# A change to a kernel

A Trainium2 kernel in raw Bass. Each change is traced through the code before it is run; then its result is given, and at the end why.

## The inputs

From the reference program:

~~~python
D_MODEL = 1024
BATCH = 1
SEQ = 512
DEPTH = 1
HEAD_DIM = 64
GRID_W = 64
NA_HEADS = 8
NA_WIN_ROWS = 8
NA_WIN_COLS = 16
NA_QCOL_BLOCK = 16
NA_KCOL_BLOCK = NA_QCOL_BLOCK + NA_WIN_COLS
DIL_CONFIGS = ((128, 1), (512, 4), (2048, 16))
DIL_HEADS_PER_GROUP = 4
DIL_N_GROUPS = len(DIL_CONFIGS)
DIL_QBLOCK = 64
ROT_DIM = HEAD_DIM // 4
ROPE_THETA = 500000.0
NA_WIDTH = NA_HEADS * HEAD_DIM
DIL_WIDTH = DIL_N_GROUPS * DIL_HEADS_PER_GROUP * HEAD_DIM
DIL_OUT_WIDTH = DIL_HEADS_PER_GROUP * HEAD_DIM
IN_WIDTH = 3 * NA_WIDTH + 3 * DIL_WIDTH + 2 * D_MODEL
PEER_HEADS = 8
PEER_NKEYS = 128
PEER_NEXPERTS = PEER_NKEYS * PEER_NKEYS
PEER_QDIM = 256
PEER_TOPK = 16
PEER_CHUNK = 256
PLE_DIM = 256
RMS_EPS = 1e-6
DEPTH_2 = 2
CHUNK = 64
N_EVEN = (DEPTH_2 + 1) // 2
N_ODD = DEPTH_2 // 2
DIFF_HEADS = 4
DIFF_HEAD_DIM = 64
DIFF_V_DIM = 2 * DIFF_HEAD_DIM
DIFF_WIDTH = DIFF_HEADS * DIFF_V_DIM
Q_BLOCK = 128
POOL_WINDOWS = (2, 4, 8, 16)
POOL_GROUPS = len(POOL_WINDOWS)
def setup_inputs(seed=0):
    out = dict(first_inputs(seed))
    for name, value in second_inputs(seed + 1).items():
        if name != "x":
            out[name + "_2"] = value
    return out
def setup_inputs(seed=0):
    import zlib
    import numpy as np
    out = dict(_drawn_inputs(seed))
    spreads = {}
    factors = {'qk_norm_dil': 2.931,
     'norm_ple': 3.419,
     'norm_final_2': 8.08,
     'ab_lambda_2': 3.387,
     'ab_subln_2': 5.201,
     'gla_b_gk_2': 3.288,
     'gla_norm_2': 27.522,
     'norm_ffn_2': 3.887}
    for name, (base, spread) in spreads.items():
        noise = np.random.default_rng([zlib.crc32(name.encode()), seed]).standard_normal(out[name].shape)
        drawn = base * np.exp(spread * noise) if base else spread * noise
        out[name] = jnp.asarray(drawn.astype(out[name].dtype))
    for name, factor in factors.items():
        out[name] = (out[name] * factor).astype(out[name].dtype)
    return out
~~~

## The kernel

This version passes the check below. Parts that the changes do not touch are left out, as marked.

~~~python
from contextlib import ExitStack
import concourse.bass as bass
from concourse import mybir
import numpy as np
F32 = mybir.dt.float32
F32R = mybir.dt.float32r
U32 = mybir.dt.uint32
I32 = mybir.dt.int32
ACT = mybir.ActivationFunctionType
ALU = mybir.AluOpType
AX = mybir.AxisListType
P = 128
T = 512
D = 1024
DC = D // P
TT = T // P
EPS = 1e-6
HD = 64
RING = 4
# ... lines 20 to 30 left out
PH, NK, TOPK = 8, 128, 16
GB = 64
TD = T - P
# ... lines 34 to 40 stand in the diff
NCH = T // CH
LEVELS = (64, 32, 16, 8, 4, 2, 1)
# ... lines 43 to 49 left out
T_GATE = 30
T_OUT = 54
T_QUERY = 62
T_U = 78
T_V = T_U + 128
T_PLE = T_V + 128
T_AB = T_PLE + 10
T_ABO = T_AB + 16
T_F0 = T_ABO + 8
T_GLA = T_F0 + 64
# ... lines 60 to 68 stand in the diff
W_AB = W_PLE + 10
W_F0 = W_AB + 24
# ... lines 71 to 105 left out
M_ID, M_D, M_256, M_128, M_64, M_ROT = range(6)
# ... lines 107 to 109 left out
def rounded(n):
    return n + 1 - sum(w <= n for w in WHOLE)
# ... lines 112 to 131 left out
def constants():
# ... lines 133 to 166 left out
    iota = np.broadcast_to(np.arange(P, dtype=f), (P, P)).copy()
# ... lines 168 to 179 left out
def program(nc, a, out, gates):
    with ExitStack() as ctx:
        sems = {}
        def S(name):
            if name not in sems:
                sems[name] = ctx.enter_context(nc.semaphore(name))
            return sems[name]
        def sb(name, shape, dt=F32):
            return ctx.enter_context(nc.sbuf_tensor("s_" + name, shape, dt))
        placed = [0]
        def over(base, words, shape, dt):
            placed[0] += 1
            return nc.alloc_sbuf_tensor_at(f"s_over{placed[0]}", shape, dt, offset=base + 4 * words)
# ... lines 193 to 196 left out
        ring = sb("ring", [P, RING, DC, P])
        rhigh = sb("rhigh", [P, RING, DC, P], F32R)
        ARENA = 55 * T
# ... lines 200 to 202 left out
        sq_at = nc.sbuf_base
        sq = sb("sq", [P, 2, T])
        std = sb("std", [P, 2, T])
        rstd_at = nc.sbuf_base
        rstd = sb("rstd", [P, 2, T])
        sq_sum = rstd[:, 1, :]
        r_row = rstd[:, 0, :]
        r0, eps_v = rstd[:, 0, :], rstd[:, 1, :]
# ... lines 211 to 220 stand in the diff
                return sb12[:, 0, 2 * c + e, u:u + 1], sb12[:, 1, 2 * c + e, u:u + 1]
            if s < NA0:
                j, c = divmod(s - 8, 2)
                return sa[:, 0, 2 * c + e, j:j + 1], sa[:, 1, 2 * c + e, j:j + 1]
            return st1[:, s % 2, e:e + 1], st1[:, s % 2, 4 + e:5 + e]
        def mat(n):
            return mats[:, n, :]
        def col(c):
            return small[:, c:c + 1]
        class Area:
            def __init__(self, at=0):
                self.at = at
            def take(self, *dims, dt=F32):
                size = int(np.prod(dims))
                if dt is F32R:
                    v = over(arena_at, self.at, [P, *dims], dt)
                    self.at += size
                    return v[tuple(slice(None) for _ in range(len(dims) + 1))]
                v = arena[:, self.at:self.at + size]
                self.at += size
                assert self.at <= ARENA, self.at
                if dt is not F32:
                    v = v.bitcast(dt)
                if len(dims) == 1:
                    return v
                names = "abcd"[:len(dims)]
                left = " ".join(names)
                return v.rearrange(f"p ({left}) -> p {left}", **dict(zip(names[1:], dims[1:])))
# ... lines 249 to 273 left out
        A.at = at_work
# ... lines 275 to 284 left out
        A.at = at_work + 6 * T
# ... lines 286 to 292 left out
        mS = Area(0).take(2, DC, T, dt=F32R)
        B = Area(2 * DC * T)
# ... lines 295 to 298 left out
        shares = nc.dram_tensor("shares", (8, T), F32, kind="Internal").ap()
# ... lines 300 to 312 stand in the diff
        sbk = C2.take(8, P)
# ... lines 314 to 320 stand in the diff
        tix = C.take(8, 16, dt=U32)
        tixf = C.take(8, 16)
# ... lines 323 to 351 stand in the diff
        et = E.take(2, T)
        F = Area()
# ... lines 354 to 399 left out
        def _(sp):
# ... lines 401 to 404 left out
            def tile(n, src):
                if n >= RING:
                    sp.wait_ge(S("tile_done"), n - RING + 1)
                sp.dma_start(ring[:, n % RING, :, :], src).then_inc(S(f"w{n % RING}"), 16)
            def tiles(n0, n1, src0):
                for n in range(n0, n1):
                    tile(n, a["w"][src0 + n - n0])
# ... lines 412 to 485 left out
            for e in range(2):
                for n in range(2):
                    for c in range(2):
# ... lines 489 to 495 stand in the diff
            tiles(T_QUERY + RING, T_QUERY + 6, T_QUERY + RING)
            root_out(1, 2)
            root_in(1)
            tiles(T_QUERY + 6, T_U, T_QUERY + 6)
            def act_in(k, n):
                sp.dma_start(va_in[:, k % 4, 0:TD], acts[bass.ds(n, 1), :, 0:TD].rearrange("n p t -> p (n t)"))\
                    .then_inc(S(f"a_in{k % 4}"), 16)
                sp.dma_start(gtile[:, k % 4, 0:TD], gtab[bass.ds(n, 1)].rearrange("n p t -> p (n t)"))\
                    .then_inc(S(f"a_in{k % 4}"), 16)
            def act_out(k):
                sp.wait_ge(S("e_read"), k + 1)
                sp.dma_start(acts[k], ua[:, k % 4, :]).then_inc(S(f"a_out{k % 4}"), 16)
            def down(layer, g, c):
                return a["w2"][layer, 8 * g:8 * g + 8, :, c, :].rearrange("k p o -> p k o")
            for k in range(NK):
# ... lines 511 to 534 stand in the diff
                sp.dma_start(ring[:, n % RING, :, :], a["ev"][bass.ds(g * 16 + r, 1)].rearrange("n e c o -> e (n c) o"))\
                    .then_inc(S(f"w{n % RING}"), 16)
# ... lines 537 to 542 stand in the diff
                sp.wait_ge(S("e_raw"), r + 5)
                act_in(r, 8 + r)
            with sp.Fori(0, 7) as g:
                for r in range(16):
                    out_tile(g, r + 4)
                    sp.wait_ge(S("e_raw"), g * 16 + (r + 9))
                    act_in(r, g * 16 + (r + 12))
            sp.dma_start(pT, a["pT"]).then_inc(S("masks_in"), 16)
            for r in range(12):
                n = 116 + r
                tile(T_V + n, a["ev"][n] if n < LAST else a["ev"][LAST:, :, n - LAST, :].rearrange("k p o -> p k o"))
                if r < 4:
                    sp.wait_ge(S("e_raw"), 121 + r)
# ... lines 556 to 564 left out
            for i in range(4, 16):
                tile(T_AB + i, a["w"][W_AB + AB_ORDER[i]])
                if i == 5:
                    sp.wait_ge(S("s_copied"), 8)
# ... lines 569 to 578 left out
            sp.dma_start(gkw, a["gkw"]).then_inc(S("tables_in"), 16)
            sp.dma_start(gku[0:16, :], a["gku"]).then_inc(S("tables_in"), 16)
            sp.dma_start(scan, a["c_scan"]).then_inc(S("tables_in"), 16)
# ... lines 582 to 594 left out
        def _(gp):
            def split(s, n, g=0, step=0):
                gp.wait_ge(S("w_high"), g * step + rounded(n))
                gp.tensor_tensor(rlow[:, s, :, :], ring[:, s, :, :], rhigh[:, s, :, :].bitcast(F32),
                                 ALU.subtract).then_inc(S("w_split"), 1)
            def splits(n0, n1):
                turns = (n1 - n0) // RING
                if turns > 1:
                    with gp.Fori(0, turns) as g:
                        for n in range(n0, n0 + RING):
                            split(n % RING, n, g, RING)
                    n0 += turns * RING
                for n in range(n0, n1):
                    split(n % RING, n)
            def keep(n):
# ... lines 610 to 615 stand in the diff
            gp.wait_ge(S("w_high"), 1)
            gp.tensor_tensor(rlow[:, 0, 4:8, :], ring[:, 0, 4:8, :], rhigh[:, 0, 4:8, :].bitcast(F32),
                             ALU.subtract).then_inc(S("w_split"), 1)
# ... lines 619 to 625 left out
            for i in range(20):
                v = sq[:, i % 2, :]
                gp.wait_ge(S("qk_sq"), i + 1)
                gp.tensor_tensor(v, v, eps_v, ALU.add).then_inc(S("qk_eps"), 1)
                if i >= 1:
                    square_low(i - 1)
                splits(RING - 1 + i, RING + i)
            square_low(19)
            splits(RING + 19, T_GATE)
# ... lines 635 to 641 stand in the diff
                gp.indirect_dma_start(vrow[j % VR], None, rows,
                                      bass.IndirectOffsetOnAxis(ap=s_row[:, j:j + 1], axis=0))\
                    .then_inc(S(f"vrow{j // 2 % (VR // 2)}"), 16)
            def pick_act(j):
                if j % 16 == 0 and j >= 32:
                    gp.wait_ge(S("sp_mul"), j // 16 - 1)
# ... lines 648 to 659 stand in the diff
                pick_act(i)
            gp.wait_ge(S("tile_done"), T_V)
# ... lines 662 to 665 left out
            for r in range(RING, NK):
                picks = list(range(acts_picked(r - 1), acts_picked(r)))
# ... lines 668 to 673 left out
            gp.wait_ge(S("w_split"), T_PLE)
# ... lines 675 to 680 left out
            for gi in range(4):
                gp.wait_ge(S("d_copied"), 4 + gi + 1)
                src = du[:, gi, :]
                gp.wait_ge(S("rstd_done"), 4)
                gp.tensor_tensor(src, src, r_row, ALU.mult).then_inc(S("pool_a"), 1)
                n += 1
                gp.wait_ge(S("pool_a"), n)
                for lvl in range(gi + 1):
# ... lines 689 to 691 left out
                    gp.tensor_tensor(d2[:, w:T], src[:, w:T], src[:, 0:T - w], ALU.add).then_inc(S("pool_a"), 1)
                    n += 1
                    gp.wait_ge(S("pool_a"), n)
                    src = d2
                gp.tensor_tensor(src, src, poolc[:, gi, :], ALU.mult).then_inc(S("pool_b"), 1)
                gp.wait_ge(S("pool_b"), gi + 1)
                gp.tensor_tensor(du[:, gi, :], src, du[:, gi, :], ALU.subtract).then_inc(S("pooled"), 1)
# ... lines 699 to 715 left out
        def _(pe):
            mm = pe.matmul
# ... lines 718 to 939 left out
            for i in range(PH + 1):
# ... lines 941 to 949 left out
                if i >= 1:
                    s = i - 1
                    if s == 0:
                        pe.wait_ge(S("tables_in"), 64)
                    pe.wait_ge(S("q_copied"), 2 * s + 2)
                    if s >= 2:
                        pe.wait_ge(S("s_copied"), s - 1)
# ... lines 957 to 962 left out
            def up(n, e, g=0, step=0, h=hS):
                pe.wait_ge(S("w_split"), g * step + (n + 1))
                if e >= 4:
                    pe.wait_ge(S("e_read"), g * step + (e - 3))
                for c in range(DC):
                    m = three(pb[:, e % 4, :], rhigh[:, n % RING, c, :], rlow[:, n % RING, c, :], h[:, 0, c, :],
                              h[:, 1, c, :], c == 0, c == DC - 1)
                m.then_inc(S("tile_done"), 1)
            def down(n, e, x, half, g=0, step=0):
                c = (x - X_MIX) % 8
                pe.wait_ge(S("w_split"), g * step + (n + 1))
# ... lines 974 to 976 left out
                for k in range(8):
                    m = three(pb[:, 4 + c % 4, :], rhigh[:, n % RING, k, :], rlow[:, n % RING, k, :],
                              actS[:, half, 0, k, :], actS[:, half, 1, k, :], k == 0, k == 7)
# ... lines 980 to 1008 stand in the diff
                pe.wait_ge(S("w_split"), g * step + (n + 1))
                pe.wait_ge(S("e_act"), g * step + (k + 1))
                for c in (4, 5, 6, 7, 0, 1, 2, 3):
                    if k == 0 and c == 0 and not step:
                        pe.wait_ge(S("e_read"), NK)
                    m = three(pb[:, c, 0:TD], rhigh[:, n % RING, c, :], rlow[:, n % RING, c, :],
                              actE[:, k % NA, 0, :], actE[:, k % NA, 1, :], k == 0 and not step, False)
                m.then_inc(S("tile_done"), 1)
            def rows_turned(c):
                for y in s_sum:
                    mm(pb[:, c, TD:T], y[:, c * P:(c + 1) * P], mat(M_ID), start=False, stop=False)
            def last_experts(c):
                n = T_V + LAST + c
                pe.wait_ge(S("w_split"), n + 1)
                pe.wait_ge(S("e_act"), NK)
                for k in range(DC):
# ... lines 1025 to 1031 stand in the diff
                for k in range(16, 32):
                    expert(k, g, 16)
            for k in range(112, LAST):
                expert(k)
            pe.wait_ge(S("sp_fma"), NK)
# ... lines 1037 to 1062 left out
            def diff_value(n, bank, chunks=range(DC)):
# ... lines 1064 to 1068 left out
                if n % TT == TT - 1:
                    pe.wait_ge(S("dv_done"), n + 1)
                    pe.sem_inc(S("tile_done"), 2)
# ... lines 1072 to 1168 left out
            def last_down(n, x):
                w = slot(n)
                pe.wait_ge(S("x_upd"), x - 3)
                def part(h, chunks):
# ... lines 1173 to 1329 left out
        def _(sc):
# ... lines 1331 to 1340 left out
            def part(s, count):
# ... lines 1342 to 1377 left out
            for i in range(22):
# ... lines 1379 to 1383 left out
                if i >= 2:
# ... lines 1385 to 1389 left out
                    sc.activation(std[:, j % 2, :], pb[:, 2 + j % 2, :], ACT.Sqrt,
                                  scale=64.0 if query else 1.0).then_inc(S("qk_std"), 1)
# ... lines 1392 to 1439 left out
            def first_between(i):
                if i < 2:
                    value(18 + i)
                if i == NA0 + 8:
                    sc.wait_ge(S("dil_stat"), 3)
                    sc.activation(e12, e12, ACT.Exp).then_inc(S("dil_stat"), 1)
# ... lines 1446 to 1449 left out
            for c in range(6):
                sc.activation(cat_high[:, c, :], cat[:, c, :], ACT.Copy).then_inc(S("cat_rounded"), 1)
            for o in range(DC + 1):
                if o < DC:
                    for e in range(2):
                        parts(T_GATE + 3 * o + e + 3)
# ... lines 1456 to 1460 left out
            for o in range(DC):
# ... lines 1462 to 1467 stand in the diff
                        parts(T_QUERY + 2 * i + half + 3)
                        sc.wait_ge(S("tile_done"), T_QUERY + 2 * i + half + 1)
                        if i >= 2:
                            sc.wait_ge(S("s_done"), i - 1)
                        sc.activation(qh[:, i % 2, half, :], pb[:, (0, 6)[i % 2] + half, :], ACT.Copy)\
# ... lines 1473 to 1478 left out
                if i >= 1:
# ... lines 1480 to 1482 left out
                    for t in range(TT):
# ... lines 1484 to 1489 stand in the diff
                if k >= 4:
                    sc.wait_ge(S(f"a_out{k % 4}"), 16 * (k // 4))
                sc.activation(ua[:, k % 4, :], pb[:, k % 4, :], ACT.Gelu).then_inc(S("e_read"), 1)
            def act_high(e, half, k, g=0, step=0):
                sc.wait_ge(S("e_raw"), g * step + (e + 1))
                sc.activation(actS[:, half, 0, k, :], std[:, k % 2, :], ACT.Copy).then_inc(S("e_high"), 1)
            def gated_high(k, g=0, step=0):
                sc.wait_ge(S("e_raw"), g * step + (k + 1))
# ... lines 1498 to 1538 stand in the diff
            with sc.Fori(0, 6) as g:
                for r in range(8, 24):
                    m = T_V + r + 3
                    part(m % RING, g * 64 + 16 * (m // RING + 1))
                    gated_high(8 + r, g, 16)
            made[0] = T_V + 107
# ... lines 1545 to 1555 left out
            def hidden(t0, e0, k_next, x_next):
                for i, (kind, j) in enumerate(ffn_tiles()):
# ... lines 1558 to 1568 left out
                    sc.activation(std[:, j % 2, :], ga[:, j % 2, :], ACT.Square).then_inc(S("e_raw"), 1)
# ... lines 1570 to 1586 left out
            def diff_value(n, bank):
                sc.wait_ge(S("dv_done"), n + 1)
                h = n // TT * 2 * P
                sc.activation(dv[:, n % TT, h:h + 2 * P], pb[:, bank, 0:2 * P], ACT.Identity,
                              scale=r_col[:, n % TT:n % TT + 1]).then_inc(S("d_copied"), 1)
# ... lines 1592 to 1624 left out
            def root():
                sc.wait_ge(S("do_sq"), 16)
                sc.activation(st3[:, 0:16], st3[:, 0:16], ACT.Sqrt, bias=col(C_EPS + 2),
                              scale=1.0 / (P * (1.0 - LAM_INIT) ** 2)).then_inc(S("do_std"), 1)
# ... lines 1629 to 1665 left out
            def lin_value(n):
# ... lines 1667 to 1670 left out
                sc.activation(lv[:, n % TT, h:h + 2 * P], pb[:, 4 + (n + 1) % 4, 0:2 * P], ACT.Identity,
                              scale=r_col[:, n % TT:n % TT + 1]).then_inc(S("lv_copied"), 1)
# ... lines 1673 to 1725 left out
            for c in range(NCH):
                src = pb[:, c % 2 * 6:c % 2 * 6 + 2, :].rearrange("p b (v i) -> p (b v) i", i=CH)
# ... lines 1728 to 1750 left out
        def _(ve):
# ... lines 1752 to 1875 left out
            def flat(v):
# ... lines 1877 to 1924 left out
            def merge(o, to):
# ... lines 1926 to 1928 left out
                for e in range(2):
                    ve.wait_ge(S("tile_done"), T_GATE + 3 * o + e + 1)
                    ve.tensor_tensor(sig[:, o % 2, e, :], pb[:, b0 + e, :], r0, ALU.mult).then_inc(S("g_scaled"), 1)
                ve.wait_ge(S("tile_done"), T_GATE + 3 * o + 3)
# ... lines 1933 to 1951 left out
            split(H_UP,
# ... lines 1953 to 1958 stand in the diff
                if i >= 1:
                    ve.wait_ge(S("tk_step"), 4 * i)
# ... lines 1961 to 1975 stand in the diff
                m.then_inc(S("tk_step"), 1)
                ve.tensor_tensor(cand.rearrange("p t (a b) -> p t a b", b=16),
# ... lines 1978 to 1983 stand in the diff
                ve.tensor_copy(tixf, tix).then_inc(S("tk_step"), 1)
                ve.wait_ge(S("tk_step"), 4 * i + 3)
                for t in range(TT):
                    m = ve.max(score[:, t, i, 0:8], cand[:, t, :])
                m.then_inc(S("tk_max"), 1)
                ve.wait_ge(S("tk_max"), 4 * i + 3)
                for t in range(TT):
# ... lines 1991 to 1996 stand in the diff
                m.then_inc(S("tk_max"), 1)
                ve.wait_ge(S("tk_max"), 4 * i + 4)
# ... lines 1999 to 2005 stand in the diff
                ve.tensor_copy(pabf, pab).then_inc(S("pick_step"), 1)
                ve.wait_ge(S("pick_step"), 6 * i + 4)
                if i >= 1:
                    ve.wait_ge(S("sel_done"), 2 * i)
                for e in range(2):
# ... lines 2011 to 2016 stand in the diff
                    m = ve.tensor_tensor(v, v, tixf[:, 4 * e:4 * e + 4, :].unsqueeze(2)
# ... lines 2018 to 2078 stand in the diff
                                 ALU.subtract).then_inc(S("e_act"), 1)
            def gated_low(k):
# ... lines 2081 to 2090 stand in the diff
                    ve.wait_ge(S("e_act"), g * 16 + (e - 1))
                ve.tensor_tensor(std[:, e % 2, 0:TD], va_in[:, e % 4, 0:TD], gtile[:, e % 4, 0:TD], ALU.mult)\
                    .then_inc(S("e_raw"), 1)
            def add_down(n, x, g=0, step=0):
# ... lines 2095 to 2111 stand in the diff
                    ve.wait_ge(S(f"s_act{j // 16 % 2}"), 256 * (j // 32 + 1))
                    ve.tensor_tensor(s_act[:, at], s_act[:, at], s_mul[:, at], ALU.mult).then_inc(S("sp_mul"), 1)
                    ve.wait_ge(S("sp_mul"), j // 16 + 1)
                y = s_sum[j % 2]
# ... lines 2116 to 2118 left out
                    ve.tensor_scalar(y, vrow[j % VR], s_act[:, j:j + 1], None, ALU.mult).then_inc(S("sp_fma"), 1)
                else:
# ... lines 2121 to 2133 stand in the diff
                if 1 <= r < NK - 3:
                    weight_low(T_V + r + 3)
                if r + 8 < NK:
# ... lines 2137 to 2141 left out
                if r >= LAST:
                    ve.wait_ge(S("tile_done"), T_V + r + 1)
# ... lines 2144 to 2149 left out
            for o in range(DC):
# ... lines 2151 to 2156 left out
                ve.tensor_tensor(xT[:, o, :], xT[:, o, :], et[:, o % 2, :], ALU.add).then_inc(S("x_upd"), 1)
# ... lines 2158 to 2170 left out
            ve.tensor_tensor(lam[:, 4:5], lam[:, 3:4], lam[:, 2:3], ALU.subtract).then_inc(S("own_step"), 1)
            ve.wait_ge(S("own_step"), 53)
            ve.tensor_scalar(lam[:, 5:6], lam[:, 4:5], -LAM_INIT, None, ALU.add).then_inc(S("own_step"), 1)
# ... lines 2174 to 2412 left out
def kernel(x, p, norm_mix, w_in, qk_norm_na, na_rel_bias, qk_norm_dil, w_branch_na, w_branch_dil, w_out,
# ... lines 2414 to 2418 left out
    def tiles(w, k=DC):
        w = np.asarray(w)
        return w.reshape(k, P, w.shape[1] // P, P).transpose(2, 1, 0, 3)
# ... lines 2422 to 2427 left out
    gates = np.stack([w_in0[30:38], w_in0[38:46], branches], 1).reshape(24, P, DC, P)
# ... lines 2429 to 2452 left out
    at = np.arange(P)
# ... lines 2454 to 2478 left out
    gate_table = nc.dram_tensor("gates", (T // GB, NK, NK, GB), F32, kind="Internal").ap()
# ... lines 2480 to 2483 left out
~~~

## The check

Each version is built for the chip and then run in the instruction-level simulator with its race detector on. The run must end, and the outputs must be finite and agree with the reference within bounds. A version can fail by a data race, a semaphore race, a deadlock, NaN or inf, wrong values, a read of memory that it has not written, or a refusal by the build. The simulator fills memory that was never written with NaN and refuses most reads of bytes that still belong to an earlier tile.

## Change 1, to the kernel above

~~~diff
--- before.py
+++ after.py
@@ -34,7 +34,7 @@
 VR = 12
 NA = 16
 LAST = NK - DC
-G_PART = [0, 32, 48, 64, 80, 96, 112, NK]
+ZW, ZN, ZQ = 256, 8, 24
 SP0, SP1 = 8, 118
 LAM_INIT = 0.8 - 0.6 * 1.0
 CH = P
@@ -60,9 +60,8 @@
 T_GLO = T_GLA + 24
 T_F1 = T_GLO + 8
 T_END = T_F1 + 64
-U_TOP = 36
-U_GATE = TD // 8
-U_REST = U_TOP + U_GATE
+U_LOW = T_U + 2
+LOWS_1, LOWS = 4, 8
 W_QKNA, W_QKD = 0, 8
 W_VA, W_VD12 = 20, 24
 W_PLE = T_U
@@ -211,10 +210,9 @@
         mats = sb("mats", [P, 6, P])
         small = sb("small", [P, C_END])
         r_col = sb("r_col", [P, 8])
+        zero = sb("zero", [P, ZW])
         pb = ctx.enter_context(nc.psum_tensor("pb", [P, 8, 512], F32))
         rlow = over(ring_at, 0, [P, RING, DC, P], F32R)
-        def table_part(j, e):
-            return pb[:, 4 + 2 * j:6 + 2 * j, :].rearrange("p b (t e i) -> p e i (b t)", t=2, e=2)[:, e]
         def first_stat(s, e):
             if s < 8:
                 u, c = divmod(s, 2)
@@ -300,13 +298,14 @@
         acts = nc.dram_tensor("acts", (NK, P, T), F32, kind="Internal").ap()
         acts1 = acts.rearrange("n p (t one) -> (n p t) one", one=1)
         rows = a["ev"].rearrange("n e c o -> (n e) (c o)")
-        gtab = gates.rearrange("b n p t -> (b n p t)")[0:NK * NK * TD].rearrange("(n p t) -> n p t", p=NK, t=TD)
+        gflat = gates.rearrange("b n p t -> (b n p t)")[0:NK * NK * TD]
+        gtab = gflat.rearrange("(n p t) -> n p t", p=NK, t=TD)
+        gate1 = gflat.rearrange("(n one) -> n one", one=1)
+        gzero = gflat.rearrange("(q p n c) -> q p n c", q=ZQ, p=P, c=ZW)
         actS = Area().take(2, 2, 8, T, dt=F32R)
         actE = Area().take(NA, 2, TD, dt=F32R)
         ga = Area(2 * 2 * 8 * T).take(2, T)
         pT = Area(2 * 2 * 8 * T + 2 * T).take(2, T)
-        C = Area()
-        gbuf = C.take(2, P, GB)
         C2 = Area()
         qh = C2.take(2, 2, T)
         ssb = C2.take(PH, 8, P)
@@ -314,7 +313,8 @@
         cand = C2.take(4, 256)
         cand2 = C2.take(4, 256)
         oneh = C2.take(2, 64, 16)
-        assert C2.at <= 2 * P * GB
+        C = Area(2 * P * GB)
+        assert C2.at <= C.at
         keys = C.take(2, P)
         iota = C.take(P)
         top = C.take(8, 16)
@@ -323,29 +323,28 @@
         pos = C.take(64, dt=U32)
         pab = C.take(2, 64, dt=U32)
         pabf = C.take(2, 64)
-        choice = C.take(2, TT, P)
+        choice = C.take(2, TT, 16)
         score = C.take(TT, PH, TOPK)
-        gsum = C.take(TT * PH)
-        at_ch = C.at
-        chT = C.take(3, T)
-        g_high = C.take(T, dt=F32R)
-        g_ratio = C.take(T)
-        oh1 = C.take(16, 2, P, dt=F32R)
-        oh2 = [over(at, 0, [P, 8, P], F32R) for at in (sq_at, rstd_at)]
-        at_ua = C.at
-        ua = C.take(4, T)
+        gsum = C.take(TT)
+        chosen = C.take(TT, P)
+        g_at = C.take(TT - 1, P, dt=U32)
+        g_atf = C.take(TT - 1, 16)
+        gneg = C.take(2, TT, 16)
+        tok = C.take(TT)
         s_row = C.take(P, dt=U32)
         s_el = C.take(P, dt=U32)
         s_act = C.take(P)
-        s_tok = C.take(1)
+        at_ch = ARENA - 2 * DC * T
+        assert C.at <= at_ch
         s_mul = score[:, TT - 1, :, :].rearrange("p h k -> p (h k)")
         C.at = at_ch
         va_in = C.take(4, T)
         gtile = C.take(4, T)
         vrow = [Area(NA * 2 * TD + 1024 * i).take(1024) for i in range(4)] + [C.take(1024) for i in range(2)] +\
             [over(hs_at, 1024 * i, [P, 1024], F32)[:, :] for i in range(6)]
-        C.at = at_ua
-        s_sum = [Area(2 * P * GB).take(1024), C.take(1024)]
+        at_ua = C.at
+        ua = C.take(4, T)
+        s_sum = [Area(2 * P * GB).take(1024), Area(at_ua).take(1024)]
         hF = Area(ARENA - 2 * DC * T).take(2, DC, T, dt=F32R)
         E = Area()
         esig = E.take(2, T)
@@ -489,7 +488,12 @@
                         q = 4 * n + 2 * c + e
                         sp.dma_start(g_row[e * HD:(e + 1) * HD, n, c, :],
                                      shares[q:q + 1, :].to_broadcast([HD, T])).then_inc(S("st_moved"), 16)
-            tiles(T_GATE + RING, T_QUERY + RING, T_GATE + RING)
+            sp.wait_ge(S("zeroed"), 1)
+            for q in range(ZQ):
+                tile(T_GATE + RING + q, a["w"][T_GATE + RING + q])
+                sp.dma_start(gzero[q], zero[:, :].unsqueeze(1).to_broadcast([P, NK * NK * TD // (ZQ * P * ZW), ZW]))\
+                    .then_inc(S("table_zero"), 16)
+            tiles(T_GATE + RING + ZQ, T_QUERY + RING, T_GATE + RING + ZQ)
             sp.wait_ge(S("x_upd"), X_MIX)
             sp.dma_start(keys, a["keys"]).then_inc(S("tables_in"), 16)
             sp.dma_start(iota, a["c_iota"]).then_inc(S("tables_in"), 16)
@@ -511,24 +515,11 @@
                 tile(T_U + k, a["eu"][k])
                 if k >= 4:
                     act_out(k - 4)
-                b, r = divmod(k - 4 - U_TOP, 8)
-                part = (r + 1) % 8
-                b -= part > 0
-                if part < 7 and 0 <= b < TD // GB:
-                    i0, i1 = G_PART[part:part + 2]
-                    sp.wait_ge(S("gb_copied"), (b + 1) * (GB // 4))
-                    sp.dma_start(gtab[i0:i1, :, b * GB:(b + 1) * GB].rearrange("n p t -> p n t"), gbuf[:, b % 2, i0:i1, :])\
-                        .then_inc(S(f"gates_out{b % 2}"), 16)
-                if k == U_REST + 13:
-                    for e in range(2):
-                        sp.wait_ge(S(f"gates_out{e}"), 7 * 8 * (TD // GB))
-                    for e in range(4):
-                        sp.wait_ge(S(f"a_out{e}"), 32)
-                        act_in(e, e)
-                if 114 <= k < 118:
-                    j = k - 110
-                    sp.wait_ge(S("e_raw"), j - 3)
-                    act_in(j, j)
+            for t in range(TT - 1):
+                sp.wait_ge(S(f"g_put{t}"), 16 * PH * TOPK)
+            for e in range(4):
+                sp.wait_ge(S(f"a_out{e}"), 32)
+                act_in(e, e)
             def out_tile(g, r):
                 n = T_V + r
                 sp.wait_ge(S("tile_done"), g * 16 + (n - RING + 1))
@@ -537,6 +528,8 @@
             for r in range(4):
                 tile(T_V + r, a["ev"][r])
                 act_out(124 + r)
+                sp.wait_ge(S("e_raw"), r + 1)
+                act_in(4 + r, 4 + r)
             for e in range(4):
                 sp.wait_ge(S(f"a_out{e}"), 16 * 32)
             for r in range(4):
@@ -610,6 +603,7 @@
                 gp.wait_ge(S(f"w{n % RING}"), 16 * (n // RING + 1))
                 gp.wait_ge(S("w_split"), n)
                 gp.sem_inc(S("w_split"), 1)
+            gp.memset(zero[:, :], 0.0).then_inc(S("zeroed"), 1)
             gp.wait_ge(S("half_high"), 1)
             gp.tensor_tensor(rlow[:, 0, 0:4, :], ring[:, 0, 0:4, :], rhigh[:, 0, 0:4, :].bitcast(F32),
                              ALU.subtract).then_inc(S("half_split"), 1)
@@ -635,7 +629,18 @@
             for o in range(DC):
                 splits(T_GATE + 3 * o, T_GATE + 3 * o + 3)
             splits(T_OUT, T_QUERY)
-            splits(T_QUERY, T_U + 120)
+            splits(T_QUERY, U_LOW)
+            gp.wait_ge(S("table_zero"), 16 * ZQ)
+            for h in range(PH):
+                gp.wait_ge(S("gate_done"), h + 1)
+                for t in range(TT - 1):
+                    if h >= 1:
+                        gp.wait_ge(S(f"g_put{t}"), 16 * TOPK * h)
+                    for k in range(TOPK):
+                        n = h * TOPK + k
+                        gp.indirect_dma_start(gate1, bass.IndirectOffsetOnAxis(ap=g_at[:, t, n:n + 1], axis=0),
+                                              score[:, t, h, k:k + 1], None, compute_op=ALU.add)\
+                            .then_inc(S(f"g_put{t}"), 16)
             def fetch_row(j):
                 if j >= VR:
                     gp.wait_ge(S("sp_fma"), j - VR + 1)
@@ -648,12 +653,9 @@
                 gp.indirect_dma_start(s_act[:, j:j + 1], None, acts1,
                                       bass.IndirectOffsetOnAxis(ap=s_el[:, j:j + 1], axis=0))\
                     .then_inc(S(f"s_act{j // 16 % 2}"), 16)
-            gp.wait_ge(S("gate_sum"), 13)
-            for e in range(2):
-                gp.wait_ge(S(f"gates_out{e}"), 7 * 8 * (TD // GB))
+            gp.wait_ge(S("s_listed"), 4)
             for j in range(6):
                 fetch_row(j)
-            splits(T_U + 120, T_V + RING)
             for e in range(4):
                 gp.wait_ge(S(f"a_out{e}"), 16 * 32)
             for i in range(4):
@@ -980,29 +982,7 @@
                 m.then_inc(S("tile_done"), 1)
             pe.wait_ge(S("s_copied"), 7)
             pe.wait_ge(S("h_done"), H_UP + 8)
-            for k in range(U_TOP - 3):
-                up(T_U + k, k)
-            pe.wait_ge(S("gate_done"), 1)
-            for n in range(3):
-                for t in range(TT):
-                    src = (choice[:, n, t, :] if n < 2 else
-                           score[:, t, :, :].rearrange("p h k -> p (h k)"))
-                    m = pe.transpose(pb[:, 4 + n, t * P:(t + 1) * P], src, mat(M_ID))
-                m.then_inc(S("ch_turned"), 1)
-            for k in range(U_TOP - 3, U_TOP):
-                up(T_U + k, k)
-            pe.wait_ge(S("ch_copied"), 3)
-            for t in range(TD):
-                if t % 4 == 0 and t >= 8:
-                    pe.wait_ge(S("gb_copied"), t // 4 - 1)
-                if t % 8 == 0:
-                    pe.wait_ge(S("oh2_done"), t // 8 + 1)
-                pe.wait_ge(S("oh_low"), t + 1)
-                mm(pb[:, 4 + (t // 2) % 4, (t % 2) * 2 * P:(t % 2 + 1) * 2 * P], oh2[t // 8 % 2][:, t % 8, :],
-                   oh1[:, t % 16, :, :].rearrange("p e i -> p (e i)"), start=True, stop=True).then_inc(S("oh_used"), 1)
-                if t % 8 == 7:
-                    up(T_U + U_TOP + t // 8, U_TOP + t // 8)
-            for k in range(U_REST, NK):
+            for k in range(NK):
                 up(T_U + k, k)
             def expert(k, g=0, step=0):
                 n = T_V + k
@@ -1025,7 +1005,7 @@
                     m = three(pb[:, c, 0:TD], rhigh[:, n % RING, k, :], rlow[:, n % RING, k, :],
                               actE[:, (LAST + k) % NA, 0, :], actE[:, (LAST + k) % NA, 1, :], False, k == DC - 1)
                 m.then_inc(S("tile_done"), 1)
-            pe.wait_ge(S("gb_copied"), TD // 4)
+            pe.wait_ge(S("s_copied"), PH)
             for k in range(16):
                 expert(k)
             with pe.Fori(0, 6) as g:
@@ -1462,6 +1442,9 @@
                 parts(T_OUT + o + 3)
                 plain(1, o, X_MIX, hF)
             mean_root(1)
+            def gate_exp(h):
+                sc.wait_ge(S("gate_neg"), h + 1)
+                sc.activation(gneg[:, h % 2, :, :], gneg[:, h % 2, :, :], ACT.Exp).then_inc(S("gate_exp"), 1)
             for i in range(PH + 1):
                 if i < PH:
                     for half in range(2):
@@ -1484,6 +1467,8 @@
                         m = sc.activation(ssb[:, s, t:2 * TT:TT, :], pb[:, b0:b0 + 2, t * P:(t + 1) * P], ACT.Identity,
                                           scale=r_col[:, t:t + 1])
                     m.then_inc(S("s_copied"), 1)
+                if i == 6:
+                    gate_exp(0)
             def gelu(k):
                 parts(T_U + k + 3)
                 sc.wait_ge(S("tile_done"), T_U + k + 1)
@@ -1498,41 +1483,14 @@
                 if k >= NA:
                     sc.wait_ge(S("tile_done"), g * step + (T_V + k - NA + 1))
                 sc.activation(actE[:, k % NA, 0, :], std[:, k % 2, 0:TD], ACT.Copy).then_inc(S("e_high"), 1)
-            for k in range(U_TOP - 6):
+            for k in range(NK):
                 gelu(k)
-            sc.wait_ge(S("gate_neg"), 1)
-            v = score.rearrange("p t h k -> p (t h k)")
-            sc.activation(v, v, ACT.Exp).then_inc(S("gate_exp"), 1)
-            for k in range(U_TOP - 6, U_TOP - 3):
-                gelu(k)
-            for n in range(3):
-                sc.wait_ge(S("ch_turned"), n + 1)
-                sc.activation(chT[:, n, :], pb[:, 4 + n, :], ACT.Copy).then_inc(S("ch_copied"), 1)
-            for k in range(U_TOP - 3, U_TOP - 1):
-                gelu(k)
-            def gate_low(g):
-                for t in range(8 * g, 8 * g + 8):
-                    sc.wait_ge(S("oh_done"), t + 1)
-                    sc.activation(oh1[:, t % 16, 1, :], oh1[:, t % 16, 0, :].bitcast(F32), ACT.Identity,
-                                  scale=g_ratio[:, t:t + 1]).then_inc(S("oh_low"), 1)
-            gate_low(0)
-            gelu(U_TOP - 1)
-            for g in range(U_GATE):
-                for j in range(2):
-                    sc.wait_ge(S("oh_used"), 8 * g + 4 * j + 4)
-                    if g >= 1:
-                        sc.wait_ge(S("gb_copied"), 2 * g - 1 + j)
-                    sc.activation(std[:, j, :].rearrange("p (i t) -> p i t", t=4), table_part(j, 1), ACT.Copy)\
-                        .then_inc(S("g_half"), 1)
-                if g + 1 < U_GATE:
-                    gate_low(g + 1)
-                gelu(U_TOP + g)
-            for k in range(U_REST, NK):
-                gelu(k)
-                if 108 <= k < 112:
-                    gated_high(k - 108)
-                if 120 <= k < 124:
-                    gated_high(k - 116)
+                h, r = divmod(k - LOWS_1 + LOWS, LOWS)
+                if r == 0 and h < PH:
+                    gate_exp(h)
+                if k >= 125:
+                    for e in ((0, 1), (2, 3), (4, 5, 6, 7))[k - 125]:
+                        gated_high(e)
             for r in range(8):
                 parts(T_V + r + 3)
                 gated_high(8 + r)
@@ -1953,6 +1911,37 @@
                   lambda c, to: ve.scalar_tensor_tensor(to, xT[:, c, :], col(C_GAIN + 8 + c), r_row,
                                                         ALU.mult, ALU.mult),
                   sq, lambda c: c, hS)
+            def weight_low(n):
+                ve.wait_ge(S("w_high"), rounded(n))
+                ve.tensor_tensor(rlow[:, n % RING, :, :], ring[:, n % RING, :, :], rhigh[:, n % RING, :, :].bitcast(F32),
+                                 ALU.subtract).then_inc(S("w_split"), 1)
+            lowered = [U_LOW]
+            def low_next():
+                weight_low(lowered[0])
+                lowered[0] += 1
+            def low_beside(i, at):
+                if i == 0:
+                    return
+                if i == 1 and at < 8 - LOWS_1:
+                    return
+                if lowered[0] == U_LOW:
+                    ve.wait_ge(S("w_split"), U_LOW)
+                low_next()
+            def gate_scale(h):
+                ve.wait_ge(S("gate_exp"), h + 1)
+                g = gneg[:, h % 2, :, :]
+                ve.tensor_reduce(gsum, g, AX.X, ALU.add).then_inc(S("gate_sum"), 1)
+                ve.wait_ge(S("gate_sum"), 2 * h + 1)
+                ve.reciprocal(gsum, gsum).then_inc(S("gate_sum"), 1)
+                ve.wait_ge(S("gate_sum"), 2 * h + 2)
+                ve.tensor_tensor(score[:, :, h, :], g, gsum.unsqueeze(2).to_broadcast([P, TT, 16]), ALU.mult)\
+                    .then_inc(S("gate_done"), 1)
+            ve.wait_ge(S("tables_in"), 64)
+            for t in range(TT):
+                m = ve.tensor_tensor_reduce(sbk[:, t, :], mat(M_ID), iota, 1.0, float(t * P), ALU.mult,
+                                            ALU.add, tok[:, t:t + 1])
+            m.then_inc(S("tok_done"), 1)
+            ve.wait_ge(S("tok_done"), 1)
             for i in range(PH):
                 s1 = ssb[:, i, :, :]
                 ve.wait_ge(S("s_copied"), i + 1)
@@ -1961,15 +1950,18 @@
                 for f in range(8):
                     m = ve.max(top[:, f, 0:8], s1[:, f, :])
                 m.then_inc(S("tk_max"), 1)
+                low_beside(i, 0)
                 ve.wait_ge(S("tk_max"), 4 * i + 1)
                 for f in range(8):
                     ve.max_index(tix[:, f, 0:8], top[:, f, 0:8], s1[:, f, :])
                     m = ve.match_replace(sbk[:, f, :], top[:, f, 0:8], s1[:, f, :], -3e38)
                 m.then_inc(S("tk_step"), 1)
+                low_beside(i, 1)
                 ve.wait_ge(S("tk_step"), 4 * i + 1)
                 for f in range(8):
                     m = ve.max(top[:, f, 8:16], sbk[:, f, :])
                 m.then_inc(S("tk_max"), 1)
+                low_beside(i, 2)
                 ve.wait_ge(S("tk_max"), 4 * i + 2)
                 for f in range(8):
                     m = ve.max_index(tix[:, f, 8:16], top[:, f, 8:16], sbk[:, f, :])
@@ -1978,6 +1970,9 @@
                                  top[:, 0:4, :].unsqueeze(3).to_broadcast([P, 4, 16, 16]),
                                  top[:, 4:8, :].unsqueeze(2).to_broadcast([P, 4, 16, 16]), ALU.add)\
                     .then_inc(S("tk_step"), 1)
+                low_beside(i, 3)
+                if i >= 1:
+                    gate_scale(i - 1)
                 ve.wait_ge(S("tk_step"), 4 * i + 2)
                 if i >= 1:
                     ve.wait_ge(S("pick_step"), 6 * i)
@@ -1991,6 +1986,7 @@
                     ve.max_index(pos[:, t * 16:t * 16 + 8], score[:, t, i, 0:8], cand[:, t, :])
                     m = ve.match_replace(cand2[:, t, :], score[:, t, i, 0:8], cand[:, t, :], -3e38)
                 m.then_inc(S("pick_step"), 1)
+                low_beside(i, 4)
                 ve.wait_ge(S("pick_step"), 6 * i + 1)
                 for t in range(TT):
                     m = ve.max(score[:, t, i, 8:16], cand2[:, t, :])
@@ -1999,7 +1995,10 @@
                 for t in range(TT):
                     m = ve.max_index(pos[:, t * 16 + 8:t * 16 + 16], score[:, t, i, 8:16], cand2[:, t, :])
                 m.then_inc(S("pick_step"), 1)
+                low_beside(i, 5)
                 ve.wait_ge(S("pick_step"), 6 * i + 2)
+                ve.tensor_tensor(gneg[:, i % 2, :, :], score[:, :, i, :], score[:, :, i, 0:1].to_broadcast([P, TT, 16]),
+                                 ALU.subtract).then_inc(S("gate_neg"), 1)
                 ve.tensor_scalar(pab[:, 0, :], pos, 4, None, ALU.logical_shift_right)
                 ve.tensor_scalar(pab[:, 1, :], pos, 15, None, ALU.bitwise_and).then_inc(S("pick_step"), 1)
                 ve.wait_ge(S("pick_step"), 6 * i + 3)
@@ -2011,6 +2010,7 @@
                     m = ve.tensor_tensor(oneh[:, e, :, :], pabf[:, e, :].unsqueeze(2).to_broadcast([P, 64, 16]),
                                          iota[:, 0:16].unsqueeze(1).to_broadcast([P, 64, 16]), ALU.is_equal)
                 m.then_inc(S("pick_step"), 1)
+                low_beside(i, 6)
                 ve.wait_ge(S("pick_step"), 6 * i + 5)
                 for e in range(2):
                     v = oneh[:, e, :, :].rearrange("p (t k) j -> p t k j", k=16)
@@ -2018,61 +2018,31 @@
                                          .to_broadcast([P, 4, 16, 16]), ALU.mult)
                 m.then_inc(S("pick_step"), 1)
                 ve.wait_ge(S("pick_step"), 6 * i + 6)
+                if i >= 1:
+                    ve.wait_ge(S("at_step"), 3 * i)
                 for e in range(2):
-                    ve.tensor_reduce(choice[:, e, :, i * 16:(i + 1) * 16],
-                                     oneh[:, e, :, :].rearrange("p (t k) j -> p t k j", k=16),
+                    ve.tensor_reduce(choice[:, e, :, :], oneh[:, e, :, :].rearrange("p (t k) j -> p t k j", k=16),
                                      AX.X, ALU.add).then_inc(S("sel_done"), 1)
-            ve.wait_ge(S("sel_done"), 2 * PH)
-            ve.tensor_tensor(cand.rearrange("p t n -> p (t n)")[:, 0:512]
-                             .rearrange("p (a k) -> p a k", k=16),
-                             score.rearrange("p t h k -> p (t h) k"),
-                             score[:, :, :, 0:1].rearrange("p t h k -> p (t h) k").to_broadcast([P, 32, 16]),
-                             ALU.subtract).then_inc(S("gate_sum"), 1)
-            ve.wait_ge(S("gate_sum"), 1)
-            ve.tensor_copy(score.rearrange("p t h k -> p (t h k)"),
-                           cand.rearrange("p t n -> p (t n)")[:, 0:512]).then_inc(S("gate_neg"), 1)
-            ve.wait_ge(S("gate_exp"), 1)
-            ve.tensor_reduce(gsum, score.rearrange("p t h k -> p (t h) k"), AX.X, ALU.add)\
-                .then_inc(S("gate_sum"), 1)
-            ve.wait_ge(S("gate_sum"), 2)
-            ve.reciprocal(gsum, gsum).then_inc(S("gate_sum"), 1)
-            ve.wait_ge(S("gate_sum"), 3)
-            ve.tensor_tensor(score.rearrange("p t h k -> p (t h) k"), score.rearrange("p t h k -> p (t h) k"),
-                             gsum.unsqueeze(2).to_broadcast([P, 32, 16]), ALU.mult)\
-                .then_inc(S("gate_done"), 1)
-            ve.wait_ge(S("ch_copied"), 3)
-            g_inv = std[:, 0, :]
-            ve.tensor_copy(g_high, chT[:, 2, :]).then_inc(S("gate_sum"), 1)
-            ve.wait_ge(S("gate_sum"), 4)
-            ve.tensor_tensor(g_ratio, chT[:, 2, :], g_high.bitcast(F32), ALU.subtract).then_inc(S("gate_sum"), 1)
-            ve.tensor_scalar(g_inv, g_high.bitcast(F32), 1e-30, None, ALU.max).then_inc(S("gate_sum"), 1)
-            ve.wait_ge(S("gate_sum"), 6)
-            ve.reciprocal(g_inv, g_inv).then_inc(S("gate_sum"), 1)
-            ve.wait_ge(S("gate_sum"), 7)
-            ve.tensor_tensor(g_ratio, g_ratio, g_inv, ALU.mult).then_inc(S("gate_sum"), 1)
-            ve.wait_ge(S("gate_sum"), 8)
-            def gate_sum(g):
-                b, t0 = divmod(8 * g, GB)
-                if b >= 2 and t0 == 0:
-                    ve.wait_ge(S(f"gates_out{b % 2}"), 7 * 16 * (b // 2))
-                for j in range(2):
-                    ve.wait_ge(S("g_half"), 2 * g + j + 1)
-                    ve.tensor_tensor(gbuf[:, b % 2, :, t0 + 4 * j:t0 + 4 * j + 4], table_part(j, 0),
-                                     std[:, j, :].rearrange("p (i t) -> p i t", t=4), ALU.add)\
-                        .then_inc(S("gb_copied"), 1)
-            for g in range(U_GATE):
-                if g >= 2:
-                    ve.wait_ge(S("oh_used"), 8 * (g - 1))
-                tokens = slice(8 * g, 8 * g + 8)
-                ve.tensor_tensor(oh2[g % 2][:, :, :], iota.unsqueeze(1).to_broadcast([P, 8, P]),
-                                 chT[:, 1, tokens].unsqueeze(2).to_broadcast([P, 8, P]), ALU.is_equal)\
-                    .then_inc(S("oh2_done"), 1)
-                for t in range(8 * g, 8 * g + 8):
-                    ve.tensor_scalar(oh1[:, t % 16, 0, :], iota, chT[:, 0, t:t + 1], g_high[:, t:t + 1].bitcast(F32),
-                                     ALU.is_equal, ALU.mult).then_inc(S("oh_done"), 1)
-                if g >= 1:
-                    gate_sum(g - 1)
-            gate_sum(U_GATE - 1)
+                low_beside(i, 7)
+                ve.wait_ge(S("sel_done"), 2 * i + 2)
+                picks = slice(i * TOPK, (i + 1) * TOPK)
+                ve.scalar_tensor_tensor(chosen[:, :, picks], choice[:, 0, :, :], float(NK), choice[:, 1, :, :],
+                                        ALU.mult, ALU.add).then_inc(S("at_step"), 1)
+                ve.wait_ge(S("at_step"), 3 * i + 1)
+                ve.scalar_tensor_tensor(g_atf, chosen[:, 0:TT - 1, picks], float(TD),
+                                        tok[:, 0:TT - 1].unsqueeze(2).to_broadcast([P, TT - 1, 16]),
+                                        ALU.mult, ALU.add).then_inc(S("at_step"), 1)
+                ve.wait_ge(S("at_step"), 3 * i + 2)
+                ve.tensor_copy(g_at[:, :, picks], g_atf).then_inc(S("at_step"), 1)
+            gate_scale(PH - 1)
+            flat = tixf.rearrange("p f k -> p (f k)")
+            ve.tensor_copy(s_row, chosen[:, TT - 1, :]).then_inc(S("s_listed"), 1)
+            ve.scalar_tensor_tensor(flat, chosen[:, TT - 1, :], float(T), tok[:, TT - 1:TT].to_broadcast([P, P]),
+                                    ALU.mult, ALU.add).then_inc(S("s_listed"), 1)
+            ve.wait_ge(S("s_listed"), 2)
+            ve.tensor_copy(s_el, flat).then_inc(S("s_listed"), 1)
+            ve.wait_ge(S("gate_done"), PH)
+            ve.sem_inc(S("s_listed"), 1)
             def act_low(e, half, k, g=0, step=0):
                 ve.wait_ge(S("e_high"), g * step + (e + 1))
                 ve.tensor_tensor(actS[:, half, 1, k, :], std[:, k % 2, :], actS[:, half, 0, k, :].bitcast(F32),
@@ -2081,10 +2051,6 @@
                 ve.wait_ge(S("e_high"), k + 1)
                 ve.tensor_tensor(actE[:, k % NA, 1, :], std[:, k % 2, 0:TD], actE[:, k % NA, 0, :].bitcast(F32),
                                  ALU.subtract).then_inc(S("e_act"), 1)
-            def weight_low(n):
-                ve.wait_ge(S("w_high"), rounded(n))
-                ve.tensor_tensor(rlow[:, n % RING, :, :], ring[:, n % RING, :, :], rhigh[:, n % RING, :, :].bitcast(F32),
-                                 ALU.subtract).then_inc(S("w_split"), 1)
             def gated(e, g=0):
                 ve.wait_ge(S(f"a_in{e % 4}"), g * 128 + 32 * (e // 4 + 1))
                 if e >= 2:
@@ -2095,17 +2061,6 @@
                 ve.wait_ge(S("tile_done"), g * step + (n + 1))
                 ve.wait_ge(S("x_upd"), g * step + (x - 7))
                 add_x((x - X_MIX) % 8, 4 + (x - X_MIX) % 4)
-            ve.tensor_tensor_reduce(top.rearrange("p f k -> p (f k)"), mat(M_ID), iota, 1.0, float(TD), ALU.mult, ALU.add,
-                                    s_tok).then_inc(S("gate_sum"), 1)
-            flat = tixf.rearrange("p f k -> p (f k)")
-            ve.scalar_tensor_tensor(flat, choice[:, 0, TT - 1, :], float(NK), choice[:, 1, TT - 1, :], ALU.mult, ALU.add)\
-                .then_inc(S("gate_sum"), 1)
-            ve.wait_ge(S("gate_sum"), 10)
-            ve.tensor_copy(s_row, flat).then_inc(S("gate_sum"), 1)
-            ve.scalar_tensor_tensor(top.rearrange("p f k -> p (f k)"), flat, float(T), s_tok.to_broadcast([P, P]),
-                                    ALU.mult, ALU.add).then_inc(S("gate_sum"), 1)
-            ve.wait_ge(S("gate_sum"), 12)
-            ve.tensor_copy(s_el, top.rearrange("p f k -> p (f k)")).then_inc(S("gate_sum"), 1)
             def add_row(j):
                 if j % 16 == 0:
                     at = slice(j, j + 16)
@@ -2121,13 +2076,17 @@
                     ve.wait_ge(S("sp_fma"), j - 1)
                     ve.scalar_tensor_tensor(y, vrow[j % VR], s_act[:, j:j + 1], y, ALU.mult, ALU.add)\
                         .then_inc(S("sp_fma"), 1)
+            while lowered[0] < T_V:
+                low_next()
             for k in range(8):
                 gated(k)
                 if k >= 1:
                     gated_low(k - 1)
+                if k % 2:
+                    low_next()
             gated_low(7)
             gated(8)
-            ve.wait_ge(S("w_split"), T_V + RING)
+            assert lowered[0] == T_V + RING
             for r in range(NK):
                 if r + 9 < NK:
                     gated(9 + r)
~~~

### Trace

1. Hunks in order.
- Constants: `G_PART` becomes `ZW, ZN, ZQ = 256, 8, 24`; `U_TOP/U_GATE/U_REST` become `U_LOW = T_U + 2`, `LOWS_1, LOWS = 4, 8`.
- SBUF: new `zero` [P,256]; `table_part` goes. DRAM views `gflat`, `gtab`, `gate1`, `gzero`.
- Arena: `gbuf`, `chT`, `g_high`, `g_ratio`, `oh1` go (and `oh2`, which lay over `sq` and `rstd`); `chosen`, `g_at`, `g_atf`, `gneg`, `tok` appear; `va_in`, `gtile`, `vrow[4:6]`, `ua` move.
- SP: zeroes the table (`zeroed`, `table_zero`), waits `g_put{t}`, moves `act_in(0..7)` later.
- Pool: memset; splits stop at `U_LOW`; 384 accumulating scatters; `fetch_row` waits `s_listed`.
- PE: transposes and table matmuls removed. ACT: `gate_exp(h)` per head; `gated_high(0..7)` at k 125..127.
- DVE: `weight_low` from tile 80 interleaved with the heads; gates and addresses per head.

2. Arena offsets in words. C2: `qh` 0..2048, `ssb` ..10240, `sbk` ..11264, `cand` ..12288, `cand2` ..13312, `oneh` ..15360, under 16384. C: keys 16640, iota 16768, top 16896, tix 17024, tixf 17152, pos 17216, pab 17344, pabf 17472, choice 17600, score 18112, gsum 18116, chosen 18628, g_at 19012, g_atf 19060, gneg 19188, tok 19192, s_row/s_el/s_act 19576. `at_ch` = 28160 - 8192 = 19968, so the assert holds. Then va_in 22016, gtile 24064, two vrows 26112, ua 28160 = ARENA exactly, which `self.at <= ARENA` allows. `zero` adds 1024 bytes. The full SBUF total needs omitted allocations, so it cannot be formed; this remains a small build risk.

3. Aliases. `va_in`, `gtile` and `ua` now lie inside `hF`, which the query matmuls read. The first `ua` write is in `gelu(0)`, after `tile_done` T_U+1, when every query matmul is finished. `vrow[0:4]` at 12288..16384 lies over `cand2` and `oneh`; Pool writes it only after `s_listed` 4, which follows the last `sel_done` wait. `s_sum[1]` covers `ua[0:2]`; its first write needs gathered `s_act`, issued after `a_out` 512. `sbk` is written earlier than before, by the token reduction. It waits `tables_in` 64, and the keys behind that count follow `x_upd >= X_MIX`, so the mixing phase is over.

4. Table indices. NK*NK*TD = 6291456 = 24*128*8*256, so `gzero` covers `gflat` exactly, and `gates` holds 8388608. An address is `(a*128+b)*384 + tok`, at most 6291455, below 2^24 and exact in fp32. The `s_el` maximum is 8388607, also exact. `gtab` reads expert*384+t in the same order. `tok[:, t]` is p + 128t.

5. Do accumulating scatters collide? Within one DMA the 128 tokens differ, so no index repeats, as the Trainium skill's DMA page demands. Within a head the 16 picks of one token are different experts. Different t are different tokens. Across heads the same expert may recur for a token; there `gp.wait_ge(S(f"g_put{t}"), 16 * TOPK * h)` waits for every earlier DMA of that t, as the skill asks for accumulates on shared bytes. The count is full each time, so no partial increments can stand in. Zeroing precedes through `table_zero` 384; SP reads `gtab` after 2048 on all three semaphores. How the detector treats dynamic addresses is not printed.

6. Sources of the scatter. `score[:, t, h, k]` is final at `gate_done` h+1. `g_at` for h was copied before `gate_scale(h)` was issued: for h=0 in head 0 against head 1, for h=7 before the trailing call. Between them DVE waits on `gate_exp` and on `gate_sum` of later DVE operations, so the copy is finished. Later heads write other columns.

7. Same-engine reuse. `choice` is overwritten after `at_step` 3i, which also covers `g_atf`. `gneg[i%2]` was read by `gate_scale(i-2)` in head i-1; head i-1 then waits on later DVE counts such as `pick_step` 6(i-1)+6. `gsum` is likewise separated. RAW pairs each carry a wait: `gate_sum` 2h+1 and 2h+2, `at_step` 3i+1 and 3i+2, `s_listed` 2.

8. `w_split` ownership. Pool makes counts up to 80. DVE's first `low_beside` (i=1, at=4) waits `w_split` 80 before adding. Lows: head 1 makes 80..83, head 2 84..91, head 7 124..131, then to 205, then four more at k=1,3,5,7 to 209. The loop resumes at r=1 with T_V+4. No tile is skipped or done twice.

9. Could DVE and ACT block each other? DVE's low of tile n needs `parts(n)` in `gelu(n-81)`, whose predecessor needs tile n-4 split; that is always earlier. `gate_exp(0)` stands at i=6 and needs head 0, which contains no lows. `gate_exp(h)` follows `gelu(8h-4)`: h=1 at k=4, h=7 at k=52. Its `gate_neg` h+1 comes in head h after at=5; for h=2 that is after tile 89, needing `gelu(8)`, before k=12. `gate_scale(2)` in head 3 follows lows 92..95, needing `gelu(14)`, behind `gate_exp(2)`, already met. For h=7, `gelu(52)` needs tile 130 split, and head 7 reaches 131. No cycle.

10. The hand-over. SP finishes the k loop, waits `g_put` and `a_out` 32, and loads 0..3. ACT `gelu(125)` needs tile 206, loaded by r=0 next, with `tile_done` 203 available. It then needs `e_raw` 2; DVE does `gated(0)`, `gated(1)`, `gated_low(0)`, low 206. `gelu(126)` needs tile 207: SP r=0 passes `act_out(124)` and `e_raw` 1. `gated_high(2,3)` need `e_raw` 4, given before `gated_low(2)`.

11. Last trips of the hand-over. `gated(4)` uses `act_in(4)` from r=0. `gelu(127)` needs tile 208 at r=2, whose `tile_done` 205 is available; `gated_high(4..7)` follow as DVE supplies `gated(4..7)`. Low 209 needs `parts(T_V+3)`, which ACT makes right after `gated_high(7)`. `gated(8)` needs `act_in(8)`, which SP issues before the first out tile, after `a_out` 512 and `e_raw` 5; `gelu(127)` and `gated(4)` supply these. SP's `e_raw` r+1 guards `va_in[r]` reuse. It closes.

12. PSUM. `up` stays in banks 0..3 behind `s_copied` 7. Experts begin in 4..7 behind `s_copied` PH, and enter bank 0 after `e_read` NK. No table reader remains in 4..7.

13. Weighing: no certain fault was found. The riskiest new access is the accumulating scatter into `gate1`, closed by the per-head `g_put{t}` wait with unique tokens within a DMA. Residual risks are the detector's view of dynamic DRAM writes and SBUF space. The forecast is a pass.

Verdict before the run: it passes the check (chance of passing: 80 in 100).

### Result

The version passed the check. It also gave the right result on a Trainium2 chip.

## Why change 1 passed

A near version failed with a data race:

~~~text
RaceCondition: Single-core race (core 0)
WRITE(s_arena) without proper synchronization with prior op WRITE(s_arena) which is DVE instruction #382, but this WRITE is only synchronized with DVE instructions through #379.
Prior Instruction I-21800 : DVE TENSOR_TENSOR_REDUCE wait:S[tables_in]>=64 out=[dt.float32@s_arena_set+16768:[[28160, 128], [1, 128]], dt.float32@s_arena_set+19188:[[28160, 128], [1, 1]]] in=[dt.float32@s_mats_set:[[768, 128], [1, 128]], dt.float32@s_arena_set+16640:[[28160, 128], [1, 128]], 0, 1] isa_opcode=174 verify=True op_name=TENSOR_TENSOR_REDUCE rd1_en=True subdim=0 shape=CustomDveShape.TTSS imm2=0.0 row=2 perf_max=0 stateful=False 
[cut]
~~~

From that version to this one:

~~~diff
--- before.py
+++ after.py
@@ -1939,5 +1939,5 @@
             ve.wait_ge(S("tables_in"), 64)
             for t in range(TT):
-                m = ve.tensor_tensor_reduce(top.rearrange("p f k -> p (f k)"), mat(M_ID), iota, 1.0, float(t * P), ALU.mult,
+                m = ve.tensor_tensor_reduce(sbk[:, t, :], mat(M_ID), iota, 1.0, float(t * P), ALU.mult,
                                             ALU.add, tok[:, t:t + 1])
             m.then_inc(S("tok_done"), 1)
~~~

The token numbers are the tight place. Four `ve.tensor_tensor_reduce` instructions are issued in a row; only the last increments `tok_done`, and no wait stands between them. They are clean because each has its own outputs: `sbk[:, t, :]` for the discarded product and `tok[:, t:t + 1]` for the sum. `ve.wait_ge(S("tok_done"), 1)` then comes before the heads overwrite `sbk` or read `tok`.

The near version sent all four products to `top.rearrange("p f k -> p (f k)")`. The message's prior instruction writes arena word 16768 for 128 words, which is `top`, and word 19188, which is `tok[:, 0:1]`: it is the turn t = 0. The later write is cut off, but the two versions differ only in this destination, so the clash is on `top`. The next instruction to write `top` is the turn t = 1, and no wait stands before it. The rule comes from the message: two DVE writes of the same bytes need proper synchronization, a wait or an explicit drain between them, even on one queue.

The larger new risk, adding gates in DRAM, is held by `gp.wait_ge(S(f"g_put{t}"), 16 * TOPK * h)`. Each DMA carries distinct tokens, a token's picks within a head are distinct experts, and heads that may repeat an expert are separated by a full count. The DMA page asks for both.

The trace in hindsight. The forecast was right. Step 5 closed the main risk, the accumulating scatter. The trace is incomplete where the near version broke: step 3 looked at `sbk` only for its earlier first write, and step 7 listed waits between dependent pairs, but neither asked whether the four unseparated reductions share a destination. They do not: `sbk[:, t, :]` gives four ranges of 128 words. The run settles the two doubts left in step 13, the SBUF total and the detector's treatment of dynamic DRAM writes in this program. Step 3 leans partly on left-out lines, since the earlier increments of `tables_in` are not printed.

To carry over. When a change adds a run of DVE instructions with one increment at the end, check every output of each, the unused product of a reduction included, for bytes shared between turns. For accumulating scatters, check unique indices within a DMA and a full-count wait between DMAs that can repeat one.
